# A change to a kernel

A Trainium2 kernel in Tile. Each change is traced through the code before it is run; then its result is given, and at the end why.

## The inputs

From the reference program:

~~~python
D_MODEL = 1024
BATCH = 1
SEQ = 2048
DEPTH = 1
CHUNK = 64
MIX_WIDTH = D_MODEL
LRU_WIDTH = MIX_WIDTH // 2
ATT_WIDTH = MIX_WIDTH - LRU_WIDTH
LRU_BLOCKS = 8
LRU_BLOCK_W = LRU_WIDTH // LRU_BLOCKS
CONV_W = 4
LRU_C = 8.0
ATT_HEADS = 8
ATT_HEAD_DIM = ATT_WIDTH // ATT_HEADS
Q_BLOCK = 128
D_FF = -(-8 * D_MODEL // (3 * 256)) * 256
IN_COLS = 2 * LRU_WIDTH + 3 * ATT_WIDTH
EPS = 1e-6
kernel_name = "hymba_rglru_stickbreaking_block"
_drawn_inputs = setup_inputs
def setup_inputs(seed: int = 0) -> dict:
    key = jax.random.key(seed)
    ks = jax.random.split(key, 20)
    f32 = jnp.float32
    nrm = lambda k, shp, sc: jax.random.normal(k, shp, f32) * sc
    gain = lambda k, shp: 1.0 + 0.05 * jax.random.normal(k, shp, f32)
    x = jax.random.normal(ks[0], (BATCH, SEQ, D_MODEL), f32)
    u = jax.random.uniform(ks[9], (DEPTH, LRU_WIDTH), f32, 0.9, 0.999)
    a0 = u ** (1.0 / LRU_C)
    lru_lambda = jnp.log(a0) - jnp.log1p(-a0)
    return {
        "x": x,
        "norm_mix": gain(ks[1], (DEPTH, D_MODEL)),
        "w_in": nrm(ks[2], (DEPTH, D_MODEL, IN_COLS), D_MODEL ** -0.5),
        "conv_w": nrm(ks[3], (DEPTH, CONV_W, LRU_WIDTH), CONV_W ** -0.5),
        "conv_b": nrm(ks[4], (DEPTH, LRU_WIDTH), 0.01),
        "w_rg": nrm(ks[5], (DEPTH, LRU_BLOCKS, LRU_BLOCK_W, LRU_BLOCK_W), LRU_BLOCK_W ** -0.5),
        "b_rg": nrm(ks[6], (DEPTH, LRU_BLOCKS, LRU_BLOCK_W), 0.01),
        "w_ig": nrm(ks[7], (DEPTH, LRU_BLOCKS, LRU_BLOCK_W, LRU_BLOCK_W), LRU_BLOCK_W ** -0.5),
        "b_ig": nrm(ks[8], (DEPTH, LRU_BLOCKS, LRU_BLOCK_W), 0.01),
        "lru_lambda": lru_lambda,
        "norm_lru_out": gain(ks[10], (DEPTH, LRU_WIDTH)),
        "norm_att_out": gain(ks[11], (DEPTH, ATT_WIDTH)),
        "w_out": nrm(ks[12], (DEPTH, MIX_WIDTH, D_MODEL), MIX_WIDTH ** -0.5),
        "norm_ffn": gain(ks[13], (DEPTH, D_MODEL)),
        "w_ffn_in": nrm(ks[14], (DEPTH, D_MODEL, 2 * D_FF), D_MODEL ** -0.5),
        "w_ffn_out": nrm(ks[15], (DEPTH, D_FF, D_MODEL), D_FF ** -0.5),
        "norm_final": gain(ks[16], (D_MODEL,)),
    }
def setup_inputs(seed=0):
    import zlib
    import numpy as np
    out = dict(_drawn_inputs(seed))
    spreads = {}
    factors = {'b_rg': 38.786, 'b_ig': 32.523}
    for name, (base, spread) in spreads.items():
        noise = np.random.default_rng([zlib.crc32(name.encode()), seed]).standard_normal(out[name].shape)
        drawn = base * np.exp(spread * noise) if base else spread * noise
        out[name] = __import__('jax').numpy.asarray(drawn.astype(out[name].dtype))
    for name, factor in factors.items():
        out[name] = (out[name] * factor).astype(out[name].dtype)
    return out
~~~

## The kernel

This version passes the check below. Parts that the changes do not touch are left out, as marked.

~~~python
import math
from contextlib import ExitStack
import concourse.bass as bass
import concourse.tile as tile
from concourse import mybir
from concourse._compat import with_exitstack
from concourse.masks import make_identity
F32 = mybir.dt.float32
F32R = mybir.dt.float32r
I32 = mybir.dt.int32
AF = mybir.ActivationFunctionType
ALU = mybir.AluOpType
PSUM = bass.MemoryType.PSUM
DRAM = bass.MemoryType.DRAM
P = 128
S = 2048
D = 1024
KD = D // P
LRU = 512
NCT = LRU // P
H = 8
DH = 64
DFF = 2816
NF = DFF // P
GT = 512
HT = 1024
NG = S // GT
TPG = GT // P
NHALF = S // HT
TPH = HT // P
EPS = 1e-6
CONV = 4
WC = 256
SCALE = 1.0 / math.sqrt(DH)
GELU_C = 2.0 * math.sqrt(2.0 / math.pi)
LAGS = (0, 1, 2, 4)
LAGW = 2
BE = 5
UB = 4
AB = 2
WB = 4
# ... lines 42 to 48 stand in the diff
SAVE0 = 2
WAIT = 4
LESS = 4
SUMS = 2
ORDER = (("a11", "b11"), ("s3", "t3"), ("s2", "t2"), ("s1", "t1"), ("a22", "t4"), ("s4", "b22"), ("a12", "b21"))
EARLY = ("b11", "t1", "t2", "t3", "t4")
DOWN = (
    (((0, 0, 1),), ((1, 0, 1), (1, 1, -1))),
    (((1, 0, 1), (0, 0, -1)), ((0, 0, 1), (1, 0, 1))),
    (((0, 1, 1), (1, 1, -1)), ((0, 1, 1), (1, 1, 1))),
    (((1, 1, 1),), ((0, 0, -1), (0, 1, 1))),
    (((0, 0, 1), (1, 1, 1)), ((0, 0, 1), (1, 1, 1))),
    (((0, 0, 1), (0, 1, 1)), ((1, 1, 1),)),
    (((1, 0, 1), (1, 1, 1)), ((0, 0, 1),)),
)
SUMS_A = (((1, 0), (1, 1), 1), ((1, 1), None, 0), ((0, 0), None, 0), ((0, 0), (0, 1), 1), ((0, 0), (1, 1), 1),
          ((1, 0), (0, 0), -1), ((0, 1), (1, 1), -1))
CH = 2
def f32(ap):
    return ap.bitcast(F32)
@with_exitstack
def tile_block(ctx: ExitStack, tc: tile.TileContext, x, w_in, w_out, w_gu, w_dn,
               g_mix, g_ffn, g_y, g_fin, lru_p, w_gate, out):
    nc = tc.nc
    const = ctx.enter_context(tc.tile_pool(name="const", bufs=1))
    dram = ctx.enter_context(tc.tile_pool(name="dram", bufs=1, space=DRAM))
# ... lines 75 to 85 left out
    x2_d = [dram.tile([GT, D], F32, name=f"x2_d{i}") for i in range(NG)]
    h2_d = [[dram.tile([P, GT], F32, name=f"h2_d{i}_{k}") for k in range(KD)] for i in range(NG)]
    t_d = {q: [h2_d[2 + int(q[2]) - 1][k + KD // 2 * (int(q[1]) - 1)] if q[0] == "b" else
               dram.tile([P, GT], F32, name=f"{q}_d{k}") for k in range(KD // 2)] for _, q in ORDER}
    NPAIR = NF // 2
    NCH = -(-NPAIR // CH)
    act_d = [[[dram.tile([P, min(CH, NPAIR - c * CH), GT], F32, name=f"act_d{i}_{p}_{c}") for c in range(NCH)]
              for p in range(len(DOWN))] for i in range(NHALF)]
    smp = ctx.enter_context(tc.tile_pool(name="smp", bufs=2))
    def rsqrt_mean(ss, n, width, name):
        v = smp.tile([P, n], F32, tag=f"v{n}", name=f"{name}_v")
        nc.vector.tensor_scalar(out=v, in0=ss, scalar1=1.0 / width, scalar2=EPS, op0=ALU.mult, op1=ALU.add)
        t = smp.tile([P, n], I32, tag=f"t{n}", name=f"{name}_t")
        nc.vector.tensor_single_scalar(t, v.bitcast(I32), 1, op=ALU.arith_shift_right)
        y = smp.tile([P, n], F32, tag=f"y{n}", name=f"{name}_y", bufs=3)
        nc.vector.tensor_scalar(out=y.bitcast(I32), in0=t, scalar1=-1.0, scalar2=float(0x5F3759DF),
                                op0=ALU.mult, op1=ALU.add)
        nc.vector.tensor_scalar(out=v, in0=v, scalar1=-0.5, scalar2=None, op0=ALU.mult)
        for it in range(3):
            a = smp.tile([P, n], F32, tag=f"a{n}", name=f"{name}_a{it}")
            nc.vector.tensor_tensor(out=a, in0=y, in1=y, op=ALU.mult)
            b = smp.tile([P, n], F32, tag=f"b{n}", name=f"{name}_b{it}")
            nc.vector.tensor_tensor(out=b, in0=a, in1=v, op=ALU.mult)
            y2 = smp.tile([P, n], F32, tag=f"y{n}", name=f"{name}_y{it}", bufs=3)
            nc.vector.scalar_tensor_tensor(out=y2, in0=b, scalar=1.5, in1=y, op0=ALU.add, op1=ALU.mult)
# ... lines 111 to 117 left out
    def mm3(ps, w_hi, w_lo, m_hi, m_lo, first, last, more=False):
        nc.tensor.matmul(ps, lhsT=w_hi, rhs=m_hi, start=first, stop=False, skip_group_check=more)
        nc.tensor.matmul(ps, lhsT=w_hi, rhs=m_lo, start=False, stop=False, skip_group_check=more)
        nc.tensor.matmul(ps, lhsT=w_lo, rhs=m_hi, start=False, stop=last, skip_group_check=more)
    base = ExitStack()
    xp = base.enter_context(tc.tile_pool(name="xp", bufs=4, side="left"))
    htp = base.enter_context(tc.tile_pool(name="htp", bufs=KD, side="left"))
    wp = base.enter_context(tc.tile_pool(name="wp", bufs=WB, side="left"))
    stg = base.enter_context(tc.tile_pool(name="stg", bufs=4, side="left"))
    ps_d = base.enter_context(tc.tile_pool(name="ps_d", bufs=3, space=PSUM, side="left"))
    mix = ExitStack()
    lrp = mix.enter_context(tc.tile_pool(name="lrp", bufs=1, side="right"))
    atp = mix.enter_context(tc.tile_pool(name="atp", bufs=2, side="right"))
    kvp = mix.enter_context(tc.tile_pool(name="kvp", bufs=6, side="right"))
    ps_z = mix.enter_context(tc.tile_pool(name="ps_z", bufs=2, space=PSUM, side="right"))
    ps_t = mix.enter_context(tc.tile_pool(name="ps_t", bufs=2, space=PSUM, side="right"))
    ps_y = mix.enter_context(tc.tile_pool(name="ps_y", bufs=1, space=PSUM, side="right"))
# ... lines 135 to 137 left out
    def load_x(g, parts=1):
        ss = smp.tile([P, TPG, 2], F32, tag="ssx", name=f"ssx{g}")
        xs = []
        for t in range(TPG):
            xt = xp.tile([P, D], F32, tag="xt", name=f"xt{g}_{t}")
            nc.sync.dma_start(out=xt, in_=x[g * GT + t * P:g * GT + (t + 1) * P, :])
            xs.append(xt)
        yield xs
        n = TPG // parts
        for t, xt in enumerate(xs):
            for i in range(2):
                sq = stg.tile([P, GT], F32, tag="s", name=f"sq{g}_{t}_{i}")
                nc.scalar.activation(sq, xt[:, i * 512:(i + 1) * 512], AF.Square, accum_out=ss[:, t, i:i + 1])
                yield xs
            if (t + 1) % n:
                continue
            t0 = t + 1 - n
            s2 = smp.tile([P, n], F32, tag=f"ssy{n}", name=f"ssy{g}_{t}")
            nc.vector.tensor_tensor(out=s2, in0=ss[:, t0:t + 1, 0], in1=ss[:, t0:t + 1, 1], op=ALU.add)
            rs = rsqrt_mean(s2, n, D, f"rx{g}_{t}")
# ... lines 158 to 161 left out
    def make_ht(g, xs):
        hts[g] = []
        for k in range(KD):
            hi = htp.tile([P, GT], F32R, tag="ht_hi", name=f"ht_hi{g}_{k}")
            lo = htp.tile([P, GT], F32R, tag="ht_lo", name=f"ht_lo{g}_{k}")
            hts[g].append((hi, lo))
# ... lines 168 to 171 left out
            nc.vector.scalar_tensor_tensor(out=lo, in0=tp, scalar=gm[:, k:k + 1], in1=f32(hi),
# ... lines 173 to 175 left out
    def load_half(src, name, key, keep):
        hi = wp.tile([P, KD // 2, WC], F32R, tag="w_hi", name=f"{name}_hi")
        lo = wp.tile([P, KD // 2, WC], F32R, tag="w_lo", name=f"{name}_lo")
        if key in kept:
            save(0)
            for t, d in zip((hi, lo), kept[key]):
                nc.sync.dma_start(out=f32(t), in_=d)
            return hi, lo
        raw = wp.tile([P, KD // 2, WC], F32, tag="w_raw", name=f"{name}_raw", bufs=2)
        nc.sync.dma_start(out=raw, in_=src)
        nc.scalar.copy(hi, raw)
        for i in range(KD // 2):
            q = slice(i, i + 1)
            nc.gpsimd.tensor_tensor(out=lo[:, q], in0=raw[:, q], in1=f32(hi[:, q]), op=ALU.subtract)
        if keep:
            kept[key] = [dram.tile([P, KD // 2, WC], F32, name=f"{name}_d{i}") for i in range(2)]
            unsaved.append((hi, lo, *kept[key]))
        save(LATE)
        return hi, lo
    def save(late):
        while len(unsaved) > late:
            hi, lo, hi_d, lo_d = unsaved.pop(0)
            nc.sync.dma_start(out=hi_d, in_=f32(hi))
            nc.sync.dma_start(out=lo_d, in_=f32(lo))
# ... lines 200 to 202 left out
    for g in range(NG):
        for n, (kind, i) in enumerate(GROUPS):
            for j in range(2):
                cg, ks = FIRST[kind] + i, slice(j * KD // 2, (j + 1) * KD // 2)
                queue.append((w_in[cg][:, ks], f"w{g}_{cg}_{j}", (cg, j),
                              g == 0 if n % SAVE0 == 0 else g == 1))
    for g in range(NG):
        for br in range(2):
            for n in range(D // WC):
                queue.append((w_out[n][:, br * KD // 2:(br + 1) * KD // 2], f"wo{g}_{br}_{n}", ("out", br, n), g < NG - 1))
    loaded, taken = [], []
    def next_half():
        taken.append(1)
        while len(loaded) < min(len(taken) + AHEAD, len(queue)):
            loaded.append(load_half(*queue[len(loaded)]))
        return loaded[len(taken) - 1]
    def next_group():
        parts = [next_half(), next_half()]
        return lambda k, cs: (parts[k // (KD // 2)][0][:, k % (KD // 2), cs],
                              parts[k // (KD // 2)][1][:, k % (KD // 2), cs])
    def proj_col(g, cg, c, w, use, mid=None):
        ps = ps_d.tile([P, GT], F32, tag="d", name=f"pj{g}_{cg}_{c}")
        for k in range(KD):
            mm3(ps, *w(k, slice(c * P, (c + 1) * P)), *hts[g][k], k == 0, k == KD - 1)
            if k < KD - 1:
                yield
        use(cg * (WC // P) + c, ps)
# ... lines 230 to 232 left out
    def proj_t(g, cg, use, mid=None):
        w = next_group()
        for c in range(WC // P):
            yield from proj_col(g, cg, c, w, use, mid)
    def keep_qk(g):
        def use(ct, ps):
            hi = stg.tile([P, GT], F32, tag="s", name=f"sh{g}_{ct}")
            lo = stg.tile([P, GT], F32, tag="s", name=f"sl{g}_{ct}")
            nc.scalar.copy(hi.bitcast(F32R), ps)
            nc.vector.tensor_tensor(out=lo, in0=ps, in1=hi, op=ALU.subtract)
# ... lines 243 to 245 left out
            for j, t in ((0, hi), (1, lo)):
                for a in range(2):
                    nc.sync.dma_start(out=dst[2 * hp + a, j], in_=t[a * DH:(a + 1) * DH, :])
        return use
    def proj_v(g, i, mid):
        w = next_group()
        h0 = i * WC // DH
        for t in range(TPG):
            ts = slice(t * P, (t + 1) * P)
            ps = ps_d.tile([P, GT], F32, tag="d", name=f"pv{g}_{i}_{t}")
            for k in range(KD):
                hi, lo = hts[g][k]
                mm3(ps[:, :WC], hi[:, ts], lo[:, ts], *w(k, slice(0, WC)), k == 0, k == KD - 1)
                if k % 2 and k < KD - 1:
                    yield
                if k == KD // 2 and t % 2:
                    yield from mid()
            vt = stg.tile([P, WC // DH, 2, DH], F32, tag="s", name=f"vt{g}_{i}_{t}")
            pv = ps[:, :WC].rearrange("p (h d) -> p h d", d=DH)
# ... lines 265 to 282 left out
    class Pair:
        def __init__(self, g, h, jj, c, kv, prev):
# ... lines 285 to 290 left out
            self.split = None
    def score(p, s):
        qd, kss, _ = p.kv()
        n = p.n[s]
        be = p.be[s] = atp.tile([P, GT], F32, tag="be", name=f"be{p.nm}_{s}", bufs=BE)
        qs = slice((2 * p.jj + s) * P, (2 * p.jj + s + 1) * P)
# ... lines 297 to 308 left out
    def scan(p, s):
        n = p.n[s]
        ur = p.u[s][:, :n + 1][:, ::-1]
        nc.vector.tensor_tensor_scan(out=ur, data0=ur, data1=zero.broadcast_to([P, n + 1]),
                                     initial=1.0 if p.prev is None else p.prev.u[s][:, 0:1],
                                     op0=ALU.mult, op1=ALU.add)
# ... lines 315 to 317 left out
    def turn(p, s):
        nb = p.n[s] // P
        if s == 0:
            ahi = atp.tile([P, TPG, 2, P], F32R, tag="ahi", name=f"ah{p.nm}", bufs=AB)
            alo = atp.tile([P, TPG, 2, P], F32R, tag="alo", name=f"al{p.nm}", bufs=AB)
            p.split = ahi, alo
            if p.n[0] < p.n[1]:
                for t in p.split:
                    nc.gpsimd.memset(f32(t[:, nb, 0, :]), 0.0)
        ahi, alo = p.split
# ... lines 328 to 330 left out
        nc.scalar.copy(ahi[:, :nb, s, :], tp[:, :nb, :])
        nc.vector.tensor_tensor(out=alo[:, :nb, s, :], in0=tp[:, :nb, :], in1=f32(ahi[:, :nb, s, :]),
                                op=ALU.subtract)
    def weigh(p):
        ahi, alo = p.split
        vs = p.kv()[2][p.c]
        nb = p.n[1] // P
        if p.prev is None:
            p.y.append(ps_y.tile([P, 2 * P], F32, tag="y", name=f"y{p.nm}"))
        y = p.y[0]
        for b in range(nb):
            first, last = p.prev is None and b == 0, p.c == 0 and b == nb - 1
            for m, t in enumerate((ahi, alo)):
                nc.tensor.matmul(y, lhsT=vs[:, b, :], rhs=t[:, b].rearrange("p s q -> p (s q)"),
                                 start=first and m == 0, stop=last and m == 1)
# ... lines 346 to 373 left out
    def attention(g):
        first = starts[g] - (LAGS[3] if g == 0 else 0)
        last = starts[g + 1] + (LAGW if g == NG - 1 else 0)
# ... lines 377 to 390 left out
    def drive(steps, fill, n_fill):
        steps = list(steps)
        total = sum(w for w, _ in steps)
        done = at = 0
# ... lines 395 to 401 left out
        for _ in fill:
            pass
    class Lru:
# ... lines 405 to 413 left out
        def conv(self, ct, ps):
# ... lines 415 to 417 left out
            nc.scalar.copy(xpad[:, CONV - 1:CONV - 1 + GT], ps)
# ... lines 419 to 421 left out
            for i in range(1, CONV):
                nc.vector.scalar_tensor_tensor(out=xc, in0=xpad[:, i:i + GT], scalar=lp[:, ct, i:i + 1],
                                               in1=xc, op0=ALU.mult, op1=ALU.add)
# ... lines 425 to 428 left out
            self.late.append((ct, xc, xh, xl))
        def gates(self):
            if not self.late:
                return
            ct, xc, xh, xl = self.late.pop(0)
            e = ct - self.cts[0]
            r, ig = self.r[:, e, :], self.ig[:, e, :]
            for gi, dst in ((0, r), (1, ig)):
                ps = ps_d.tile([P, GT], F32, tag="d", name=f"pg{self.g}_{ct}_{gi}")
                mm3(ps, wg_hi[:, ct, gi, :], wg_lo[:, ct, gi, :], xh, xl, True, True)
                nc.scalar.activation(dst, ps, AF.Sigmoid, bias=lp[:, ct, 5 + gi:6 + gi])
# ... lines 440 to 443 left out
        def recur(self):
# ... lines 445 to 452 left out
            for e in range(len(self.cts)):
                nc.vector.scalar_tensor_tensor(out=ig[:, e, :], in0=r[:, e, :], scalar=1.0, in1=ig[:, e, :],
                                               op0=ALU.add, op1=ALU.mult)
            yield
            for e, ct in enumerate(self.cts):
                nc.vector.tensor_tensor(out=ig[:, e, :], in0=ig[:, e, :], in1=th[:, e, :], op=ALU.mult)
                nc.vector.tensor_tensor_scan(out=ig[:, e, :], data0=r[:, e, :], data1=ig[:, e, :],
                                             initial=hlast[:, ct:ct + 1], op0=ALU.mult, op1=ALU.add)
                nc.vector.tensor_copy(hlast[:, ct:ct + 1], ig[:, e, GT - 1:GT])
                yield
        def piece(self):
            if next(self.todo, self) is not self:
                yield
        def gate(self, ct, ps):
# ... lines 467 to 469 left out
            nc.scalar.copy(gx, ps)
            g2 = stg.tile([P, GT], F32, tag="acc", name=f"g2{nm}", bufs=1)
            nc.scalar.activation(g2, gx, AF.Square, scale=math.sqrt(0.044715))
            nc.vector.scalar_tensor_tensor(out=g2, in0=g2, scalar=1.0, in1=gx, op0=ALU.add, op1=ALU.mult)
# ... lines 474 to 477 left out
    def prep(g):
        rec = xs = None
        rows = iter(())
        def gate_mid():
            nonlocal xs
            for _ in range(4):
                xs = next(rows, xs)
            yield
        for kind, i in GROUPS[:-1]:
# ... lines 487 to 495 left out
            elif kind == "v":
                yield from proj_v(g, i, rec.piece)
            elif kind in "kq":
# ... lines 499 to 503 left out
            if (kind, i) == ("q", 0) and g + 1 < NG:
                rows = load_x(g + 1)
                xs = next(rows)
            if (kind, i) == ("g", 1):
                for xs in rows:
                    pass
                if g == NG - 1:
                    first.append(Mix(0, 0))
                    early = [lrp.tile([P, NCT // 2, GT], F32, tag=t, name=f"y_{t}") for t in ("r", "th")]
                    for c in range(NCT):
                        first.append(early[c // 2][:, c % 2])
                        nc.sync.dma_start(out=first[-1], in_=ylru_d[0][c])
                        first[0].take(c, split=False, yt=first[-1], keep=True)
# ... lines 517 to 524 left out
        turns = make_ht(g + 1, xs) if xs else iter(())
        for k, _ in enumerate(proj_col(g, cg, WC // P - 1, w, keep_qk(g))):
            yield
            if k and xs:
                next(turns, None)
                yield
        for _ in turns:
            yield
    class Mix:
        def __init__(self, g, br):
            self.g, self.br, self.nm = g, br, f"{g}_{br}"
            self.split = []
            self.acc = stg.tile([P, GT], F32, tag="acc", name=f"acc{self.nm}", bufs=1)
        def take(self, c, sums=True, split=True, yt=None, keep=False):
            g, nm, k = self.g, f"{self.nm}_{c}_{int(split)}", self.br * NCT + c
# ... lines 540 to 542 left out
            if split:
                hi = htp.tile([P, GT], F32R, tag="ht_hi", name=f"yhi{nm}")
                lo = htp.tile([P, GT], F32R, tag="ht_lo", name=f"ylo{nm}")
                nc.scalar.activation(hi, yt, AF.Copy, scale=gy[:, k:k + 1])
                nc.vector.scalar_tensor_tensor(out=lo, in0=yt, scalar=gy[:, k:k + 1], in1=f32(hi),
                                               op0=ALU.mult, op1=ALU.subtract)
                self.split.append((hi, lo))
            if sums and c == 0:
                nc.scalar.activation(self.acc, yt, AF.Square)
            elif sums:
                sq = stg.tile([P, GT], F32, tag="s", name=f"ysq{nm}") if keep else yt
                nc.scalar.activation(sq, yt, AF.Square)
                nc.gpsimd.tensor_tensor(out=self.acc, in0=self.acc, in1=sq, op=ALU.add)
        def sums(self):
            pss = ps_d.tile([P, GT], F32, tag="d", name=f"pss{self.nm}")
            for t in range(TPG):
                nc.tensor.matmul(pss[:, t:t + 1], lhsT=self.acc[:, t * P:(t + 1) * P], rhs=ones,
                                 start=True, stop=True)
            ss = smp.tile([P, TPG], F32, tag="ssy", name=f"ssm{self.nm}")
            nc.vector.tensor_copy(ss, pss[:, :TPG])
            self.rs = rsqrt_mean(ss, TPG, LRU, f"ry{self.nm}")
        def run(self, x2, following=None, ready=NCT):
            for n in range(D // GT):
                halves = [next_half(), next_half()]
                ns = slice(n * GT, (n + 1) * GT)
                for t in range(TPG):
                    ts = slice(t * P, (t + 1) * P)
                    po = ps_d.tile([P, GT], F32, tag="d", name=f"po{self.nm}_{n}_{t}")
                    for i, (hi, lo) in enumerate(halves):
                        for c in range(NCT):
                            yh, yl = self.split[c]
                            mm3(po[:, i * WC:(i + 1) * WC], yh[:, ts], yl[:, ts], hi[:, c], lo[:, c],
# ... lines 575 to 577 left out
                    nc.vector.scalar_tensor_tensor(out=x2[t][:, ns], in0=po, scalar=self.rs[:, t:t + 1],
                                                   in1=x2[t][:, ns], op0=ALU.mult, op1=ALU.add)
                    yield
                    if following and (n, t) == (0, TPG // 2 - 1):
                        for c in range(ready):
                            following.take(c)
                    if following and ready == NCT and (n, t) == (1, SUMS):
                        following.sums()
    def load_rows(g):
        x2 = []
        for t in range(TPG):
            xt = xp.tile([P, D], F32, tag="xt", name=f"xo{g}_{t}")
            nc.sync.dma_start(out=xt, in_=x[g * GT + t * P:g * GT + (t + 1) * P, :])
            x2.append(xt)
        return x2
    def store_rows(g, x2):
        ss = smp.tile([P, TPG, 2], F32, tag="ssx", name=f"ssf{g}")
        for t in range(TPG):
            nc.sync.dma_start(out=x2_d[g][t * P:(t + 1) * P, :], in_=x2[t])
            for i in range(2):
                sq = stg.tile([P, GT], F32, tag="s", name=f"sqf{g}_{t}_{i}")
                nc.scalar.activation(sq, x2[t][:, i * 512:(i + 1) * 512], AF.Square, accum_out=ss[:, t, i:i + 1])
        s2 = smp.tile([P, TPG], F32, tag="ssy", name=f"ssg{g}")
        nc.vector.tensor_tensor(out=s2, in0=ss[:, :, 0], in1=ss[:, :, 1], op=ALU.add)
        nc.vector.tensor_copy(rsf[:, g * TPG:(g + 1) * TPG], rsqrt_mean(s2, TPG, D, f"rf{g}"))
    def turn_rows(g, x2):
# ... lines 604 to 609 left out
        for _ in range(REST):
            yield
        for k in range(KD):
# ... lines 613 to 620 left out
    def mix_out(first, *ys):
        jobs = [(g, br) for g in range(NG) for br in range(2)]
# ... lines 623 to 625 left out
        for _ in range(WAIT):
            yield
        x2 = None
        for i, (g, br) in enumerate(jobs[:-1]):
            following = Mix(*jobs[i + 1])
            if br == 0:
                x2 = load_rows(g)
            yield from cur.run(x2, following, NCT if i + 2 < len(jobs) else NCT - 1)
# ... lines 634 to 639 left out
    with tc.manual_schedule(engines={mybir.EngineType.PE}):
        for xs in load_x(0, 2):
            pass
        gm = const.tile([P, KD], F32, name="gm")
        nc.sync.dma_start(out=gm, in_=g_mix)
        gf = const.tile([P, KD], F32, name="gf")
        nc.sync.dma_start(out=gf, in_=g_ffn)
        gy = const.tile([P, KD], F32, name="gy")
# ... lines 648 to 657 left out
        nc.vector.tensor_scalar(out=dn, in0=ey, scalar1=2.0, scalar2=None, op0=ALU.add)
        rc = const.tile([P, NCT], F32, name="rc")
        nc.vector.reciprocal(out=rc, in_=dn)
        s1 = const.tile([P, NCT], F32, name="s1")
        nc.vector.tensor_tensor(out=s1, in0=ey, in1=rc, op=ALU.mult)
        s2 = const.tile([P, NCT], F32, name="s2")
        nc.vector.tensor_tensor(out=s2, in0=s1, in1=s1, op=ALU.mult)
        pol = const.tile([P, NCT], F32, name="pol")
        nc.vector.tensor_scalar(out=pol, in0=s2, scalar1=2.0 / 17, scalar2=2.0 / 15, op0=ALU.mult, op1=ALU.add)
        for n in (13, 11, 9, 7, 5, 3, 1):
# ... lines 668 to 670 left out
            nc.vector.tensor_scalar(out=pol, in0=pt, scalar1=2.0 / n, scalar2=None, op0=ALU.add)
        l1p = const.tile([P, NCT], F32, name="l1p")
        nc.vector.tensor_tensor(out=l1p, in0=pol, in1=s1, op=ALU.mult)
# ... lines 674 to 676 left out
        nc.vector.tensor_tensor(out=sp, in0=ml, in1=l1p, op=ALU.add)
# ... lines 678 to 680 left out
        for _ in make_ht(0, xs):
            pass
# ... lines 683 to 686 left out
        n_out = 2 * TPG * (D // WC)
        drive(attention(NG - 1), mix_out(*first), n_out * (2 * NG - 1) + WAIT + 2 * (KD + REST))
# ... lines 689 to 692 left out
        prp = up_r.enter_context(tc.tile_pool(name="prp", bufs=6, side="right"))
        hca = up_r.enter_context(tc.tile_pool(name="hca", bufs=1, side="right"))
        pools = {}
        tok = {}
        def prep_tokens(half, which):
            for q in which:
                pool = hca if q in EARLY else pools["hcb"]
                tok[q] = [pool.tile([P, KD // 2, GT], F32R, tag=f"{q}_{i}", name=f"{q}_{half}_{i}") for i in range(2)]
            def split(q, kk, src, pool):
                hi, lo = (t[:, kk] for t in tok[q])
                nc.scalar.copy(hi, src)
                (nc.gpsimd if pool else nc.vector).tensor_tensor(out=lo, in0=src, in1=f32(hi), op=ALU.subtract)
            for kk in range(KD // 2):
                def load(j, i):
                    t = prp.tile([P, GT], F32, tag="r", name=f"b{j}{i}_{half}_{kk}_{len(which)}")
                    nc.sync.dma_start(out=t, in_=h2_d[2 * half + i][j * KD // 2 + kk])
                    return t
                if "b11" in which:
                    b11, b12, b22 = load(0, 0), load(0, 1), load(1, 1)
                    split("b11", kk, b11, True)
                    t3 = prp.tile([P, GT], F32, tag="r", name=f"t3_{half}_{kk}")
                    nc.vector.tensor_tensor(out=t3, in0=b22, in1=b12, op=ALU.subtract)
# ... lines 715 to 729 stand in the diff
                    split("b22", kk, load(1, 1), True)
                    split("b21", kk, load(1, 0), False)
                yield
        steps = prep_tokens(0, EARLY)
        tail.sums()
        for i, _ in enumerate(tail.run(tail_x2)):
            if i % 3 == 2:
                next(steps, None)
        store_rows(NG - 1, tail_x2)
        for _ in steps:
            pass
    base.close()
    with tc.manual_schedule(engines={mybir.EngineType.PE}), up_r, ExitStack() as uctx:
        pools["hcb"] = uctx.enter_context(tc.tile_pool(name="hcb", bufs=1, side="left"))
        wrp = uctx.enter_context(tc.tile_pool(name="wrp", bufs=2, side="left"))
        wsp = uctx.enter_context(tc.tile_pool(name="wsp", bufs=WSB, side="left"))
# ... lines 746 to 788 stand in the diff
            def keep(bank, q):
                t = tmp.tile([P, GT], F32, tag="t", name=f"{q}{nm}")
                nc.scalar.copy(t, ps[bank])
                return t
            tks = tok.copy()
            product("a", 0)
            p1 = keep("a", "p1")
            done(0)
            product("c", 1)
            done(1)
            product("a", 2, True)
            u2 = keep("a", "u2")
            u3 = tmp.tile([P, GT], F32, tag="t", name=f"u3{nm}")
            nc.vector.tensor_tensor(out=u3, in0=ps["c"], in1=u2, op=ALU.add)
            done(2)
            product("d", 3)
            use(1, 1, ps["d"], u3)
            done(3)
            product("c", 4, True)
            use(1, 0, ps["c"], u2)
            done(4)
            product("d", 5, True)
            use(0, 1, ps["d"], u2)
            done(5)
            product("b", 6)
            use(0, 0, ps["b"], p1)
            done(6)
        def turn_late(g):
            for c in range(2):
                hn = []
                for t in range(TPG):
# ... lines 820 to 823 left out
                    hn.append(ht)
                yield
                for kc in range(TPG):
                    k = c * TPG + kc
                    tp = ps_u.tile([P, GT], F32, tag="b", name=f"h2t{g}_{k}")
# ... lines 829 to 834 left out
        def turns_late():
            for g in range(2, NG):
                yield from turn_late(g)
            for kk in range(K2):
                def load(j, i):
                    t = prp.tile([P, GT], F32, tag="r", name=f"b{j}{i}_1_{kk}")
                    nc.sync.dma_start(out=t, in_=h2_d[2 + i][j * K2 + kk])
                    return t
                def store(q, t, x, y):
                    nc.gpsimd.tensor_tensor(out=t, in0=x, in1=y, op=ALU.subtract)
                    nc.sync.dma_start(out=t_d[q][kk], in_=t)
                b11, b12, b22, b21 = load(0, 0), load(0, 1), load(1, 1), load(1, 0)
                t3 = prp.tile([P, GT], F32, tag="r", name=f"t3_1_{kk}")
                store("t3", t3, b22, b12)
                store("t1", b12, b12, b11)
                store("t2", b22, b22, b12)
                store("t4", b21, b21, b22)
                yield
        def split_tokens(q):
            tok[q] = [(hca if q in EARLY else pools["hcb"]).tile([P, K2, GT], F32R, tag=f"{q}_{i}", name=f"{q}_1_{i}")
                      for i in range(2)]
            for kk in range(K2):
                t = prp.tile([P, GT], F32, tag="r", name=f"{q}_1_{kk}")
                nc.sync.dma_start(out=t, in_=t_d[q][kk])
                hi, lo = (x[:, kk] for x in tok[q])
# ... lines 860 to 881 stand in the diff
                if j == 0:
                    nc.scalar.activation(c, c, AF.Silu)
                    gates[i, k] = c
                    return
                nc.vector.tensor_tensor(out=c, in0=c, in1=gates[i, k], op=ALU.mult)
                blocks[k, i] = c
                for p, (x, y, sign) in enumerate(SUMS_A):
                    if (p in stored) or x not in blocks or (y and y not in blocks):
                        continue
                    stored.add(p)
                    e = blocks[x]
                    if y:
                        e = tmp.tile([P, GT], F32, tag="e", name=f"e{half}_{fp}_{p}", bufs=EB)
# ... lines 895 to 904 stand in the diff
        gfin = x2p.tile([P, D], F32, name="gfin")
        nc.sync.dma_start(out=gfin, in_=g_fin.broadcast_to([P, D]))
        x2s = {}
        def rows(half):
            if half not in x2s:
                x2s[half] = []
                for t in range(TPH):
                    xt = x2p.tile([P, D], F32, tag=f"x2_{t}", name=f"x2_{half}_{t}")
                    gt = half * TPH + t
# ... lines 914 to 937 stand in the diff
                eng.tensor_tensor(out=lo, in0=src, in1=f32(hi), op=ALU.subtract)
                out.append((hi, lo))
            return out
        def add(half, p, t, ps):
            x2 = rows(half)
            for i, k, sign in DOWN[p][1]:
                xs = x2[i * TPG + t][:, k * GT:(k + 1) * GT]
                if sign > 0:
                    nc.vector.tensor_tensor(out=xs, in0=ps, in1=xs, op=ALU.add)
                else:
                    nc.vector.tensor_tensor(out=xs, in0=xs, in1=ps, op=ALU.subtract)
        def finish(half, t0, n, ss, os, parts):
            x2 = rows(half)
            for t in range(t0, t0 + n):
                for c in parts:
                    cs = slice(c * GT, (c + 1) * GT)
# ... lines 954 to 960 stand in the diff
            s2 = smp.tile([P, n], F32, tag=f"ssp{n}", name=f"ssp{half}_{t0}")
            nc.vector.tensor_tensor(out=s2, in0=ss[:, t0:t0 + n, 0], in1=ss[:, t0:t0 + n, 1], op=ALU.add)
            rs = rsqrt_mean(s2, n, D, f"ro{half}_{t0}")
            for t in range(t0, t0 + n):
# ... lines 965 to 971 stand in the diff
                        nc.scalar.activation(os[t, c], os[t, c], AF.Copy, scale=r)
# ... lines 973 to 1012 stand in the diff
    def chan(v):
        return np.asarray(v).reshape(-1, P).T
    def cols(w, n):
        k, m = w.shape
        return w.reshape(k // P, P, m // n, n).transpose(2, 1, 0, 3)
    w_gu = np.stack([cols(w_ffn_in[0][:, :DFF], P), cols(w_ffn_in[0][:, DFF:], P)], axis=1)
    lru_p = np.stack([chan(conv_w[0, i]) for i in range(CONV)]
                     + [chan(conv_b[0]), chan(b_rg[0]), chan(b_ig[0]), chan(lru_lambda[0])], axis=2)
    w_gate = np.zeros((P, NCT, 2, P), w_rg.dtype)
    b = LRU // w_rg.shape[1]
    for ct in range(NCT):
        for gi, w in enumerate((w_rg, w_ig)):
            for a in range(P // b):
                w_gate[a * b:(a + 1) * b, ct, gi, a * b:(a + 1) * b] = w[0, ct * (P // b) + a]
    return {
        "x": x[0],
        "w_in": cols(w_in[0], WC),
        "w_out": cols(w_out[0], WC),
        "w_gu": w_gu,
        "w_dn": w_ffn_out[0],
# ... lines 1033 to 1035 left out
        "g_fin": norm_final.reshape(1, D),
# ... lines 1037 to 1039 left out
def kernel(**inputs):
# ... lines 1041 to 1045 left out
    for name, a in _lay_out(**{k: np.asarray(v) for k, v in inputs.items()}).items():
        a = np.ascontiguousarray(a)
        arrays[f"in_{name}"] = a
        args.append(nc.dram_tensor(f"in_{name}", a.shape, mybir.dt.from_np(a.dtype), kind="ExternalInput").ap())
    out = nc.dram_tensor("out_0", (S, D), F32, kind="ExternalOutput").ap()
# ... lines 1051 to 1053 left out
    return r.results[0]["out_0"].reshape(1, S, D)
~~~

## The check

Each version is built for the chip and then run in the instruction-level simulator with its race detector on. The run must end, and the outputs must be finite and agree with the reference within bounds. A version can fail by a data race, a semaphore race, a deadlock, NaN or inf, wrong values, a read of memory that it has not written, or a refusal by the build. The simulator fills memory that was never written with NaN and refuses most reads of bytes that still belong to an earlier tile. Tile gives a tile its slot at its first write; tiles of one tag take their slots in the order in which the code first writes them, while other ready work may be reordered; a deadlock over slots is found when the kernel is built. The race detector takes semaphore waits and drains, with what follows from them, as order. Queue order serves between TensorE's matmuls and transposes, except in the row-tile case below; on another engine it does not order a compute instruction's write after an earlier compute instruction's read, whatever the distance. It also counts as data races, when nothing orders them, two engines on one PSUM bank and 32-partition quadrant, reads included; two matmuls from different row tiles of one tiling mode into one bank and quadrant; and two Pool instructions in which different Q7 cores both read or both write the same 16 partitions, the cores being counted from each operand's start partition. A wait on an engine's compute instruction covers its earlier compute instructions. Most reads of SBUF or PSUM bytes last written under another tensor's name are refused, padding included.

## Change 1, to the kernel above

~~~diff
--- before.py
+++ after.py
@@ -42,7 +42,7 @@
 WSB = 6
 CB = 8
 EB = 2
-OB = 8
+OB = 12
 REST = 8
 AHEAD = 2
 LATE = 2
@@ -715,15 +715,11 @@
                     split("t3", kk, t3, True)
                     yield
                     nc.vector.tensor_tensor(out=b12, in0=b12, in1=b11, op=ALU.subtract)
-                    if "b22" in which:
-                        split("b22", kk, b22, True)
                     nc.vector.tensor_tensor(out=b22, in0=b22, in1=b12, op=ALU.subtract)
                     split("t2", kk, b22, False)
                     yield
                     split("t1", kk, b12, False)
                     b21 = load(1, 0)
-                    if "b21" in which:
-                        split("b21", kk, b21, True)
                     nc.vector.tensor_tensor(out=b21, in0=b21, in1=b22, op=ALU.subtract)
                     split("t4", kk, b21, False)
                 else:
@@ -746,43 +742,57 @@
         tmp = uctx.enter_context(tc.tile_pool(name="tmp", bufs=3, side="left"))
         ps_u = uctx.enter_context(tc.tile_pool(name="ps_u", bufs=2, space=PSUM, side="left"))
         K2 = KD // 2
-        def prep_weights(nm, fp, j):
-            r = []
-            for i in range(2):
-                t = wrp.tile([P, KD, P], F32, tag="raw", name=f"r{nm}_{i}")
-                nc.sync.dma_start(out=t, in_=w_gu[2 * fp + i, j])
-                r.append(t)
+        jobs = [(half, fp, j) for half in range(NHALF) for fp in range(NF // 2) for j in range(2)]
+        raws = {}
+        def load_weights(n):
+            if n < len(jobs):
+                raws[n] = []
+                for i in range(2):
+                    t = wrp.tile([P, KD, P], F32, tag="raw", name=f"r{n}_{i}")
+                    nc.sync.dma_start(out=t, in_=w_gu[2 * jobs[n][1] + i, jobs[n][2]])
+                    raws[n].append(t)
+        def prep_weights(n, w):
+            if n not in raws:
+                return
+            r = raws.pop(n)
             a11, a12, a21, a22 = r[0][:, :K2], r[0][:, K2:], r[1][:, :K2], r[1][:, K2:]
-            w = {}
             def split(q, src, pool):
-                hi = wsp.tile([P, K2, P], F32R, tag="hi", name=f"{q}h{nm}")
-                lo = wsp.tile([P, K2, P], F32R, tag="lo", name=f"{q}l{nm}")
+                hi = wsp.tile([P, K2, P], F32R, tag="hi", name=f"{q}h{n}")
+                lo = wsp.tile([P, K2, P], F32R, tag="lo", name=f"{q}l{n}")
                 nc.scalar.copy(hi, src)
                 (nc.gpsimd if pool else nc.vector).tensor_tensor(out=lo, in0=src, in1=f32(hi), op=ALU.subtract)
                 w[q] = hi, lo
             def new(q, x, y, op):
-                t = wrp.tile([P, K2, P], F32, tag="s", name=f"{q}s{nm}", bufs=3)
+                t = wrp.tile([P, K2, P], F32, tag="s", name=f"{q}s{n}", bufs=3)
                 nc.vector.tensor_tensor(out=t, in0=x, in1=y, op=op)
                 return t
-            hi = wsp.tile([P, KD, P], F32R, tag="hi2", name=f"a1h{nm}", bufs=2)
-            lo = wsp.tile([P, KD, P], F32R, tag="lo2", name=f"a1l{nm}", bufs=2)
+            hi = wsp.tile([P, KD, P], F32R, tag="hi2", name=f"a1h{n}", bufs=2)
+            lo = wsp.tile([P, KD, P], F32R, tag="lo2", name=f"a1l{n}", bufs=2)
             nc.scalar.copy(hi, r[0])
             nc.gpsimd.tensor_tensor(out=lo, in0=r[0], in1=f32(hi), op=ALU.subtract)
             w["a11"], w["a12"] = (hi[:, :K2], lo[:, :K2]), (hi[:, K2:], lo[:, K2:])
+            yield
             s3 = new("s3", a11, a21, ALU.subtract)
+            s1 = new("s1", a21, a22, ALU.add)
             split("s3", s3, True)
-            s1 = new("s1", a21, a22, ALU.add)
+            yield
             s2 = new("s2", s1, a11, ALU.subtract)
             split("s2", s2, False)
+            yield
             split("s1", s1, False)
+            yield
             split("a22", a22, True)
             nc.vector.tensor_tensor(out=s2, in0=a12, in1=s2, op=ALU.subtract)
+            yield
             split("s4", s2, True)
-            return w
+            load_weights(n + 1)
+            yield
         def quad(nm, w, use, done=None):
-            ps = {q: ps_u.tile([P, GT], F32, tag=q, name=f"ps{q}{nm}") for q in "abcd"}
+            ps = {}
             def product(bank, n, more=False):
                 wq, tq = ORDER[n]
+                if not more:
+                    ps[bank] = ps_u.tile([P, GT], F32, tag=bank, name=f"ps{bank}{nm}")
                 for k in range(K2):
                     mm3(ps[bank], w[wq][0][:, k], w[wq][1][:, k], tks[tq][0][:, k], tks[tq][1][:, k],
                         not more and k == 0, not more and k == K2 - 1, more)
@@ -860,22 +870,25 @@
                 nc.scalar.copy(hi, t)
                 (nc.gpsimd if kk == 1 else nc.vector).tensor_tensor(out=lo, in0=t, in1=f32(hi), op=ALU.subtract)
         turns = turns_late()
-        jobs = [(half, fp, j) for half in range(NHALF) for fp in range(NF // 2) for j in range(2)]
         gates = {}
-        def job_name(half, fp, j):
-            return f"{half}_{fp}_{j}"
         late = tuple(t for _, t in ORDER if t not in EARLY)
-        ahead = prep_weights(job_name(*jobs[0]), *jobs[0][1:])
+        load_weights(0)
+        ahead = {}
+        for _ in prep_weights(0, ahead):
+            pass
         for _ in prep_tokens(0, late):
             pass
         for n, (half, fp, j) in enumerate(jobs):
-            w = ahead
+            w, ahead = ahead, {}
             blocks, stored = {}, set()
-            if n:
-                next(turns, None)
-                next(turns, None)
-            if n + 1 < len(jobs):
-                ahead = prep_weights(job_name(*jobs[n + 1]), *jobs[n + 1][1:])
+            parts = prep_weights(n + 1, ahead)
+            swap = n + 1 < len(jobs) and jobs[n + 1][0] != half
+            def done(i):
+                next(parts, None)
+                if i in (1, 4) and n:
+                    next(turns, None)
+                if swap:
+                    split_tokens(ORDER[i][1])
             def use(i, k, ps, part):
                 c = tmp.tile([P, GT], F32, tag="c", name=f"c{half}_{fp}_{j}_{i}{k}", bufs=CB)
                 nc.vector.tensor_tensor(out=c, in0=ps, in1=part, op=ALU.add)
@@ -895,10 +908,9 @@
                         nc.gpsimd.tensor_tensor(out=e, in0=blocks[x], in1=blocks[y],
                                                 op=ALU.add if sign > 0 else ALU.subtract)
                     nc.sync.dma_start(out=act_d[half][p][fp // CH][:, fp % CH], in_=e)
-            swap = n + 1 < len(jobs) and jobs[n + 1][0] != half
-            quad(job_name(half, fp, j), w, use, (lambda i: split_tokens(ORDER[i][1])) if swap else (lambda i: None))
+            quad(f"{half}_{fp}_{j}", w, use, done)
     with tc.manual_schedule(engines={mybir.EngineType.PE}), ExitStack() as dctx:
-        bp = dctx.enter_context(tc.tile_pool(name="bp", bufs=3, side="left"))
+        bp = dctx.enter_context(tc.tile_pool(name="bp", bufs=2, side="left"))
         x2p = dctx.enter_context(tc.tile_pool(name="x2p", bufs=1, side="left"))
         op = dctx.enter_context(tc.tile_pool(name="op", bufs=OB, side="left"))
         ps_w = dctx.enter_context(tc.tile_pool(name="ps_w", bufs=8, space=PSUM, side="left"))
@@ -914,24 +926,27 @@
                     nc.sync.dma_start(out=xt, in_=x2_d[gt // TPG][gt % TPG * P:(gt % TPG + 1) * P, :])
                     x2s[half].append(xt)
             return x2s[half]
-        def operands(half, p, c):
+        def operands(p, c):
             m = min(CH, NPAIR - c * CH)
-            nm = f"{half}_{p}_{c}"
+            nm = f"{p}_{c}"
             ta = DOWN[p][0]
-            sa = bp.tile([P, m, GT], F32, tag="act", name=f"act{nm}")
-            nc.sync.dma_start(out=sa, in_=act_d[half][p][c])
             bb = []
             for j, k, _ in ta:
-                t = bp.tile([P, m, GT], F32, tag="raw", name=f"dr{nm}_{j}{k}", bufs=6)
+                t = bp.tile([P, m, GT], F32, tag="raw", name=f"dr{nm}_{j}{k}", bufs=4)
                 r0 = c * CH * 2 * P
                 src = w_dn[r0:r0 + 2 * m * P, k * GT:(k + 1) * GT].rearrange("(m j p) c -> j p m c", j=2, p=P)
                 nc.sync.dma_start(out=t, in_=src[j])
                 bb.append(t)
+            aa = []
+            for half in range(NHALF):
+                sa = bp.tile([P, m, GT], F32, tag="act", name=f"act{half}_{nm}", bufs=3)
+                nc.sync.dma_start(out=sa, in_=act_d[half][p][c])
+                aa.append(sa)
             sb = bb[0]
             if len(ta) == 2:
                 nc.vector.tensor_tensor(out=sb, in0=bb[0], in1=bb[1], op=ALU.add if ta[1][2] > 0 else ALU.subtract)
             out = []
-            for q, src, eng in (("a", sa, nc.gpsimd), ("b", sb, nc.vector)):
+            for q, src, eng in (("b", sb, nc.vector), ("a0", aa[0], nc.gpsimd), ("a1", aa[1], nc.gpsimd)):
                 hi = bp.tile([P, m, GT], F32R, tag=f"{q}hi", name=f"{q}hi{nm}")
                 lo = bp.tile([P, m, GT], F32R, tag=f"{q}lo", name=f"{q}lo{nm}")
                 nc.scalar.copy(hi, src)
@@ -954,7 +969,7 @@
                     sq = op.tile([P, GT], F32, tag="sq", name=f"sqo{half}_{t}_{c}", bufs=1)
                     nc.scalar.activation(sq, x2[t][:, cs], AF.Square, accum_out=ss[:, t, c:c + 1])
                     o = os[t, c] = op.tile([P, GT], F32, tag="o", name=f"o{half}_{t}_{c}")
-                    if (t, c) != (TPG - 1, 0):
+                    if (half, t, c) != (NHALF - 1, TPG - 1, 0):
                         nc.gpsimd.tensor_tensor(out=o, in0=x2[t][:, cs], in1=gfin[:, cs], op=ALU.mult)
         def write(half, t0, n, ss, os):
             x2 = rows(half)
@@ -965,7 +980,7 @@
                 for c in range(2):
                     cs = slice(c * GT, (c + 1) * GT)
                     r = rs[:, t - t0:t - t0 + 1]
-                    if (t, c) == (TPG - 1, 0):
+                    if (half, t, c) == (NHALF - 1, TPG - 1, 0):
                         nc.vector.scalar_tensor_tensor(out=os[t, c], in0=x2[t][:, cs], scalar=r, in1=gfin[:, cs],
                                                        op0=ALU.mult, op1=ALU.mult)
                     elif c == 1:
@@ -973,40 +988,44 @@
                     else:
                         nc.vector.tensor_scalar(out=os[t, c], in0=os[t, c], scalar1=r, scalar2=None, op0=ALU.mult)
                     nc.sync.dma_start(out=out[half * HT + t * P:half * HT + (t + 1) * P, cs], in_=os[t, c])
-        work = [(half, p, c) for half in range(NHALF) for p in range(len(DOWN)) for c in range(NCH)]
-        ready = [operands(*w) for w in work[:2]]
+        work = [(p, c) for p in range(len(DOWN)) for c in range(NCH)]
+        ready = [operands(*w) for w in work[:1]]
         pss = {}
-        for n, (half, p, c) in enumerate(work):
-            (ahi, alo), (bhi, blo) = ready.pop(0)
-            if n + 2 < len(work):
-                ready.append(operands(*work[n + 2]))
-            if c == 0:
+        ss = [smp.tile([P, TPH, 2], F32, tag=f"sso{half}", name=f"sso{half}", bufs=1) for half in range(NHALF)]
+        os = [{} for _ in range(NHALF)]
+        for n, (p, c) in enumerate(work):
+            (bhi, blo), *a = ready.pop(0)
+            if n + 1 < len(work):
+                ready.append(operands(*work[n + 1]))
+            last = c == NCH - 1
+            for half in range(NHALF):
+                ahi, alo = a[half]
                 rows(half)
-                if p == 0:
-                    ss = smp.tile([P, TPH, 2], F32, tag="sso", name=f"sso{half}", bufs=1)
-                    os = {}
-            last = c == NCH - 1
-            for t in range(TPG):
-                if c == 0:
-                    pss[t] = ps_w.tile([P, GT], F32, tag="w", name=f"pw{half}_{p}_{t}")
-                ts = slice(t * P, (t + 1) * P)
-                m = min(CH, NPAIR - c * CH)
-                for i in range(m):
-                    mm3(pss[t], ahi[:, i, ts], alo[:, i, ts], bhi[:, i], blo[:, i],
-                        c == 0 and i == 0, last and i == m - 1)
-                if not last:
-                    continue
-                add(half, p, t, pss[t])
-                if p == len(DOWN) - 1:
-                    finish(half, t, 1, ss, os, (0,))
-                    if t >= TPG - 2:
-                        write(half, *((0, TPG - 1) if t == TPG - 2 else (t, 1)), ss, os)
-            if last and p == len(DOWN) - 2:
+                for t in range(TPG):
+                    if c == 0:
+                        pss[half, t] = ps_w.tile([P, GT], F32, tag="w", name=f"pw{half}_{p}_{t}")
+                    ps = pss[half, t]
+                    ts = slice(t * P, (t + 1) * P)
+                    m = min(CH, NPAIR - c * CH)
+                    for i in range(m):
+                        mm3(ps, ahi[:, i, ts], alo[:, i, ts], bhi[:, i], blo[:, i],
+                            c == 0 and i == 0, last and i == m - 1)
+                    if not last:
+                        continue
+                    add(half, p, t, ps)
+                    if p == len(DOWN) - 1:
+                        finish(half, t, 1, ss[half], os[half], (0,))
+                        if half == 0 and t == TPG - 1:
+                            write(half, 0, TPG, ss[half], os[half])
+                        elif half and t >= TPG - 2:
+                            write(half, *((0, TPG - 1) if t == TPG - 2 else (t, 1)), ss[half], os[half])
+            if p == len(DOWN) - 1 and c < NHALF:
                 for t in range(TPG, TPH):
-                    finish(half, t, 1, ss, os, (0, 1))
+                    finish(c, t, 1, ss[c], os[c], (0, 1))
                     if t % 2:
-                        write(half, t - 1, 2, ss, os)
-                finish(half, 0, TPG, ss, os, (1,))
+                        write(c, t - 1, 2, ss[c], os[c])
+            if p == len(DOWN) - 1 and NHALF <= c < 2 * NHALF:
+                finish(c - NHALF, 0, TPG, ss[c - NHALF], os[c - NHALF], (1,))
 def _lay_out(x, norm_mix, w_in, conv_w, conv_b, w_rg, b_rg, w_ig, b_ig, lru_lambda, norm_lru_out, norm_att_out,
              w_out, norm_ffn, w_ffn_in, w_ffn_out, norm_final):
     import numpy as np
~~~

### Trace

1. Hunks in order.
 - `OB` goes from 8 to 12, so tag "o" of pool `op` has 12 slots of 2 KiB.
 - `prep_tokens` loses the "b22" and "b21" splits from its "b11" branch.
 - `prep_weights` becomes a generator over job number `n`. `load_weights` fills `raws` (tag "raw"). `quad` creates each PSUM tile inside `product`.
 - The job loop drives weights, turns and `split_tokens` from `done(i)`.
 - `bp` goes from 3 to 2 bufs. `operands` serves both halves: "raw" 4, "act" 3, and new tags "a0hi", "a0lo", "a1hi", "a1lo".
 - The `finish` and `write` conditions now name `half`.
 - The down loop runs p, c, then half inside. `ss`, `os` and `pss` are kept per half.

2. Removed splits. The calls are `prep_tokens(0, EARLY)` and `prep_tokens(0, late)`. `EARLY` is b11 and t1 to t4, and `late` is the rest of `ORDER`, b22 and b21. The "b11" branch never saw b22 or b21 in `which`, and the else branch still splits both. Only dead code goes.

3. Does the generator finish before its weights are used? It has six yields, and `done` is called seven times per quad (0 to 6). `done(5)` runs split s4 and `load_weights(n + 1)`. Every key of `ahead` therefore exists before `w, ahead = ahead, {}` of the next trip. At n = 43, `n not in raws` returns at once and `next(parts, None)` absorbs it.

4. Raw slots. Tag "raw" in `wrp` has 2 slots, and r{n}_0 and r{n}_1 fill both. The next pair is first written after `split("a22", a22, True)` and the last `a12` read. All reads of the old pair precede it, and none depends on the new pair.

5. `wsp` tags "hi" and "lo": 6 slots, five tiles a job. While job n holds five, `done(1)` writes s3(n+1) into the sixth. `done(2)` writes s2(n+1), and product 1 has already finished with s3(n). `done(3)` follows product 2's end of s2(n), `done(4)` follows product 3's end of s1(n), and `done(5)` follows the end of a22(n). "hi2" has 2 slots, and its a12 reader, product 6 of job n-1, is earlier in PE order. Each slot request trails the release it needs.

6. PSUM in `quad`. Products 0, 1, 3 and 6 open banks a, c, d and b; 2, 4 and 5 pass `more=True` and find the key present. Four tags times 2 bufs is 8 banks. Turn tiles also use tag "b", requested at `done(1)` and `done(4)` before product 6 in trace order, so tile creation and first write agree. Their bodies are partly left out.

7. Turns. At most 2·2·(1+4)+4 = 24 steps can be needed if each transpose yields. Jobs 1 to 21 give 42 nexts, so under that count the t_d stores are traced before the swap at n = 21.

8. `operands`. Per partition, 4 raw, 3 act and 12 split slots of 4 KiB make 76 KiB, against 84 before. The order of `out` is b, a0, a1, and it is unpacked as `(bhi, blo), *a`. Shapes match, and `ss` has its own tag per half.

9. Down loop, residual rows. `rows(half)` is now called for half 0 and half 1 within n = 0. Its unchanged lines are `x2s[half] = []` and `xt = x2p.tile([P, D], F32, tag=f"x2_{t}", name=f"x2_{half}_{t}")`, with `x2p` opened as `bufs=1`. The hunks on either side leave these lines alone. The tag carries t but not half, so x2_0_4 and x2_1_4 share one slot. In the old order, half 0 was finished before `rows(1)` first wrote. Can both be live now?

10. Following x2_0_4. It is loaded at n = 0. `DOWN[0][1]` has i = 1, so `add(0, 0, 0, ps)` updates it at p = 0, c = 5. `DOWN[1][1]` holds (1,0,1), so p = 1 updates it again, and `finish(0, 4, ...)` reads it at p = 6, c = 0. Its release depends on all these accessors.

11. Following x2_1_4. Its first write is the sync DMA in `rows(1)` at n = 0, which needs the slot of step 10. `add(1, 0, 0, ps)` at p = 0, c = 5 reads and writes x2_1_4, so it waits for that DMA. It is also the reader that frees PSUM tile pw1_0_0.

12. Does PE close the circle? `ps_w` has 8 slots: pw0_0_0..3 and pw1_0_0..3 take all at p = 0. At p = 1, c = 0, half 0 takes the four that `add(0, 0, ...)` frees. Half 1 then needs pw1_1_0, but all four pw1_0 slots wait on `add(1, 0, ...)`. PE is under `manual_schedule`, so the p = 1 last-chunk products and everything at p = 6 come later. Hence release of x2_0_4 waits on p = 6, p = 6 on pw1_1_0's slot, that slot on `add(1, 0, 0)`, that on the x2_1_4 load, and the load on x2_0_4's release. The circle is closed. Reordering of other ready work does not break it, since every link is data or a slot.

13. Remaining places. At p = 6, `DOWN[6][1]` touches only i = 0, k = 0, so early `finish` of rows 4 to 7 and of column 1 reads settled values. Tag "o": column 1 of both halves holds 8, and half 0's column 0 makes 12. `write(0, 0, TPG, ...)` frees 8 before half 1 needs more. These would hold if reached.

14. Weighing. The up phase closes on its slot counts. The shared one-slot x2_t tags make two simultaneously live sets of 8 tiles compete, on every schedule. A slot deadlock is found when the kernel is built, so it precedes any stale read or wrong value. The forecast is a deadlock.

Verdict before the run: it deadlocks (chance of passing: 4 in 100).

### Result

The version deadlocked.

~~~text
DeadlockException: Deadlock detected!
Tile x2_1_0_22988 (needed by I-22989, InstDMACopy from kernel.py::926) is waiting for a slot of tag 'x2_0' of pool 'x2p' (bufs=1); all of that tag's slots are held by x2_0_0_22944.
Tile x2_1_1_22990 (needed by I-22991, InstDMACopy from kernel.py::926) is waiting for a slot of tag 'x2_1' of pool 'x2p' (bufs=1); all of that tag's slots are held by x2_0_1_22946.
Tile x2_1_2_22992 (needed by I-22993, InstDMACopy from kernel.py::926) is waiting for a slot of tag 'x2_2' of pool 'x2p' (bufs=1); all of that tag's slots are held by x2_0_2_22948.
Tile x2_1_3_22994 (needed by I-22995, InstDMACopy from kernel.py::926) is waiting for a slot of tag 'x2_3' of pool 'x2p' (bufs=1); all of that tag's slots are held by x2_0_3_22950.
Tile x2_1_4_22996 (needed by I-22997, InstDMACopy from kernel.py::926) is waiting for a slot of tag 'x2_4' of pool 'x2p' (bufs=1); all of that tag's slots are held by x2_0_4_22952.
Tile x2_1_5_22998 (needed by I-22999, InstDMACopy from kernel.py::926) is waiting for a slot of tag 'x2_5' of pool 'x2p' (bufs=1); all of that tag's slots are held by x2_0_5_22954.
Tile x2_1_6_23000 (needed by I-23001, InstDMACopy from kernel.py::926) is waiting for a slot of tag 'x2_6' of pool 'x2p' (bufs=1); all of that tag's slots are held by x2_0_6_22956.
Tile x2_1_7_23002 (needed by I-23003, InstDMACopy from kernel.py::926) is waiting for a slot of tag 'x2_7' of pool 'x2p' (bufs=1); all of that tag's slots are held by x2_0_7_22958.
Tile bhi1_2_23443 (needed by I-23445, InstTensorCopy from kernel.py::952) is waiting for a slot of tag 'bhi' of pool 'bp' (bufs=2); all of that tag's slots are held by bhi1_0_23305, bhi1_1_23366.
Tile a1hi1_2_23451 (needed by I-23453, InstTensorCopy from kernel.py::952) is waiting for a slot of tag 'a1hi' of pool 'bp' (bufs=2); all of that tag's slots are held by a1hi1_0_23313, a1hi1_1_23374.
[cut]
~~~

## Trying a fix

Steps 9 to 12 found this: the message's eight waits, x2_1_0 to x2_1_7 on slots held by x2_0_0 to x2_0_7 at bufs=1, are that circle; bhi1_2 and a1hi1_2 wait behind it. The message is cut. Each half needs its own x2 slots.

~~~diff
--- before.py
+++ after.py
@@ -922,5 +922,5 @@
                 x2s[half] = []
                 for t in range(TPH):
-                    xt = x2p.tile([P, D], F32, tag=f"x2_{t}", name=f"x2_{half}_{t}")
+                    xt = x2p.tile([P, D], F32, tag=f"x2_{half}_{t}", name=f"x2_{half}_{t}")
                     gt = half * TPH + t
                     nc.sync.dma_start(out=xt, in_=x2_d[gt // TPG][gt % TPG * P:(gt % TPG + 1) * P, :])
~~~

Sixteen one-slot tags let both halves stay live, so each add can free its PSUM slot. The price is 32 KiB more: x2p with gfin takes 68 KiB, bp 76 and op 26, 170 in all, against about 208 usable; const and smp should fit in the rest, though some of their lines are left out. The "o" and operand slots close by count. A second fault behind the cut message is the remaining risk, and a small one. Chance of passing: 88 in 100.

The patched version passed the check.

The pass confirms that 16 separate slots cure the fault, that no second fault fails this check, and that the larger total fits. The forecast rested on left-out lines for `const` and `smp`; the build bears it out. The patch adds no order and keeps the whole change, at 32 KiB more per partition. It was not run on a chip. The tags "act", "o", "sq" and "w" still omit the half, and they pass as they are, because their slots come free without waiting on the tile that wants them. One sentence of the try needs a correction: the eight waits in the message are not the whole circle. Those of x2_1_4 to x2_1_7 are its x2 slot links, those of x2_1_0 to x2_1_3 stand on rows whose release comes after the blocked products, and the PSUM and PE-order links come from the code, not from the printed part of the message.

## Why change 1 failed

A slot is held until the last accessor of its tile, and tiles of one tag share the `bufs` slots whatever their names are. The rule comes from how Tile gives out slots and from `bufs=1` on `x2p`. Before the change, all of half 0's work on its rows came before half 1's first write, so a tag without the half was enough.

On a chip. The build stops while the instructions are being ordered, so no program exists and nothing reaches a chip.

The trace in hindsight. The forecast before the first run was right. Step 9 decided it, by asking whether x2_0_4 and x2_1_4 can be live in one slot; step 11 and the PSUM count of step 12 hold. Step 12 needs a correction. `finish(0, 4, ...)` is written at p = 6, yet the row data it needs is complete after the p = 5 add, since `DOWN[5][1]` is `((1, 1, 1),)`; its release need not wait on p = 6 products. The link from the p = 5 products back to pw1_1_0 is PE order under `manual_schedule`, and also the order in which the tiles of tag "w" take their slots. The circle closes all the same, because the p = 5 products also come after p = 1, c = 0 on PE.

Most recounts agree: 6 chunks, so the last is c = 5; 44 jobs; 76 KiB against 84. The count of step 7 is too high for what it must show. At n = 21 `done(0)` calls `split_tokens` before that job's first `next(turns, None)` in `done(1)`, so only the 40 nexts of jobs 1 to 20 come before the swap. They still exceed 24. Step 7 rests on a left-out body, marked by "under that count", and step 6 notes its own. The pass of the patched version, with only the tag changed, settles the slot, turn and "o" doubts of steps 4 to 8 and 13 for this check.

To carry over. When a loop over halves moves inside another loop, check every tile whose tag omits the half: tiles that used to live one after the other may now be wanted at the same time. Too few slots only delay the later tile, unless the release of the tile that holds the slot waits, for instance through data, slots or a fixed engine order, on the tile that wants it. Then it is a deadlock, if no other slot of the tag can come free.
